# A change to a kernel

A Trainium2 kernel in Tile for eight cores. Each change is traced through the code before it is run; then its result is given, and at the end why.

## The inputs

From the reference program:

~~~python
D_MODEL = 1024
BATCH = 1
SEQ = 1024
DEPTH = 1
CHUNK = 64
SGU_BLOCK = 128
SGU_WIDTH = D_MODEL
SGU_GROUPS = 8
SGU_GROUP_DIM = SGU_WIDTH // SGU_GROUPS
RWKV_HEAD = 64
RWKV_WIDTH = D_MODEL
RWKV_HEADS = RWKV_WIDTH // RWKV_HEAD
DECAY_LORA = max(32, int(round(1.8 * D_MODEL ** 0.5 / 32)) * 32)
ICLR_LORA = max(32, int(round(1.8 * D_MODEL ** 0.5 / 32)) * 32)
GATE_LORA = max(32, int(round(0.6 * D_MODEL ** 0.8 / 32)) * 32)
D_FF = int(round(8 * D_MODEL / 3 / 128)) * 128
CONV_WIDTH = 3
LN_EPS = 1e-5
GN_EPS = 64e-5
ALPHA = (2.0 * DEPTH) ** 0.25
BETA = (8.0 * DEPTH) ** -0.25
SHIFT_W = 3 * RWKV_WIDTH + DECAY_LORA + ICLR_LORA + GATE_LORA
IN_COLS = 2 * SGU_WIDTH + SHIFT_W + 2 * D_MODEL
IN_SPLITS = [SGU_WIDTH, 2 * SGU_WIDTH, 2 * SGU_WIDTH + SHIFT_W]
RWKV_SPLITS = [RWKV_WIDTH, 2 * RWKV_WIDTH, 3 * RWKV_WIDTH, 3 * RWKV_WIDTH + DECAY_LORA,
               3 * RWKV_WIDTH + DECAY_LORA + ICLR_LORA]
_first_inputs = setup_float32
~~~

The reference program's inputs, by name, type and shape, before any split over the cores:

~~~text
x: bfloat16 [1, 1024, 1024]
ln_in_g: bfloat16 [1024]
ln_in_b: bfloat16 [1024]
w_in: bfloat16 [1, 1024, 7456]
b_gate: bfloat16 [1, 2048]
mu_shift: bfloat16 [1, 3360]
sgu_ln_g: bfloat16 [1, 1024]
sgu_ln_b: bfloat16 [1, 1024]
w_s: bfloat16 [1, 8, 128, 128]
b_s: bfloat16 [1, 8, 128]
w0: bfloat16 [1, 1024]
w2: bfloat16 [1, 64, 1024]
a0: bfloat16 [1, 1024]
a2: bfloat16 [1, 64, 1024]
g2: bfloat16 [1, 160, 1024]
k_k: bfloat16 [1, 1024]
k_a: bfloat16 [1, 1024]
r_k: bfloat16 [1, 16, 64]
lnx_g: bfloat16 [1, 1024]
lnx_b: bfloat16 [1, 1024]
w_o: bfloat16 [1, 1024, 1024]
ln1_g: bfloat16 [1, 1024]
ln1_b: bfloat16 [1, 1024]
w_up: bfloat16 [1, 1024, 5376]
conv_w: bfloat16 [1, 3, 2688]
conv_b: bfloat16 [1, 2688]
w_down: bfloat16 [1, 2688, 1024]
ln2_g: bfloat16 [1, 1024]
ln2_b: bfloat16 [1, 1024]
~~~

## The kernel

This version passes the check below. Parts that the changes do not touch are left out, as marked.

~~~python
# ... lines 1 to 3 stand in the diff
BF = mybir.dt.bfloat16
AF = mybir.ActivationFunctionType
ALU = mybir.AluOpType
ALPHA = 2.0 ** 0.25
LN_EPS = 1e-5
GN_EPS = 64e-5
CDEC = 0.6065306597126334
ALL8 = ("core_a", "core_b", "hbm")
NF = 21
DFF = 2688
def input_shard_spec():
    s = {k: (None, ALL8) for k in ("sgu_ln_g", "sgu_ln_b", "w0", "a0", "k_k", "k_a", "lnx_g", "lnx_b")}
    s.update({k: (None, None, ALL8) for k in ("w2", "a2", "g2")})
    s["w_s"] = (None, ALL8, None, None)
# ... lines 18 to 23 stand in the diff
    V, A, G, P, S = nc.vector, nc.scalar, nc.gpsimd, nc.tensor, nc.sync
    groups = [list(range(8))]
    pid_s = S.partition_id()
    def load(o, i):
        return S.dma_start(out=o, in_=i if isinstance(i, bass.AP) else i[tuple(slice(None) for _ in i.shape)])
    import contextlib
    es = contextlib.ExitStack()
    with es:
        cst = es.enter_context(tc.sbuf_pool(name="cst", bufs=1))
        pj = es.enter_context(tc.psum_pool(name="pj", bufs=3))
        pr = es.enter_context(tc.psum_pool(name="pr", bufs=3))
        pz = es.enter_context(tc.psum_pool(name="pz", bufs=2))
        late = es.enter_context(tc.sbuf_pool(name="late", bufs=1))
        ph1 = contextlib.ExitStack()
        wts = ph1.enter_context(tc.sbuf_pool(name="wts", bufs=1))
        per = ph1.enter_context(tc.sbuf_pool(name="per", bufs=1))
        tmp = ph1.enter_context(tc.sbuf_pool(name="tmp", bufs=2))
        def PJ(dt=F32, shape=(128, 512)):
            return pj.tile(list(shape), dt, name="pjt", tag="pj")
        def PR(dt=F32, shape=(128, 512)):
            return pr.tile(list(shape), dt, name="prt", tag="pr")
        def PZ(shape=(128, 64)):
            return pz.tile(list(shape), F32, name="pzt", tag="pz")
        x2 = ins["x"][0]
# ... lines 48 to 68 stand in the diff
        load(pA[5:6, 0:32], ins["mu_shift"][:, 3328:3360])
# ... lines 70 to 110 stand in the diff
            load(dst, src.broadcast_to([128, 1024]))
# ... lines 112 to 186 stand in the diff
                V.bn_stats(st[:, q, :], src[:, q * 512:(q + 1) * 512])
            mv_ = pool.tile([128, 2], F32, name=pfx + "mv")
            V.bn_aggr(mv_[:], st[:].rearrange("p a b -> p (a b)"))
            rs = pool.tile([128, 1], F32, name=pfx + "rs")
# ... lines 191 to 212 stand in the diff
            for k in range(8):
                P.matmul(ps[0:m, :], lhsT=w(k), rhs=xT[:, k, hf * T5:(hf + 1) * T5], start=k == 0, stop=k == 7)
            return ps
        last = {}
        def shift_mix(nm, w, i, hf, m=128):
            ps = proj(w, hf, m)
            o = tmp.tile([128, T5], BF, name="mx_" + nm)
            A.activation(o[0:m, :], ps[0:m, :], AF.Identity, scale=dv[0:m, i:i + 1])
            V.scalar_tensor_tensor(o[0:m, 1:T5], ps[0:m, 0:T5 - 1], pcol[0:m, i:i + 1], o[0:m, 1:T5], op0=ALU.mult, op1=ALU.add)
            if hf == 0:
                lt = per.tile([128, 1], F32, name="lt_" + nm)
                V.tensor_scalar(lt[0:m, :], ps[0:m, T5 - 1:T5], pcol[0:m, i:i + 1], None, op0=ALU.mult)
                last[nm] = lt
            else:
                V.tensor_tensor(o[0:m, 0:1], o[0:m, 0:1], last[nm][0:m, :], op=ALU.add)
            return o
        def c3(t):
            return t.rearrange("p (n t) -> p n t", t=64)
        def blk2(ps, n, lhs, rhs, start=True, stop=True):
            for h in range(2):
                sl = slice(64 * h, 64 * h + 64)
                P.matmul(ps(sl), lhsT=lhs(sl), rhs=rhs(sl), start=start, stop=stop, tile_position=(64 * h, 64 * h))
        Zt = per.tile([128, 17, 64], BF, name="Zt")
        V.memset(Zt[:, 0, :], 0.0)
# ... lines 237 to 276 stand in the diff
            V.tensor_scalar(kr[:], kx[:], C(7), None, op0=ALU.mult)
            sq = tmp.tile([128, T5], BF, name="sq", tag="s", bufs=14)
            A.activation(sq[:], kr[:], AF.Square)
            pss = PZ()
            for n in range(8):
                blk2(lambda s: pss[s, n:n + 1], n, lambda s: sq[s, n * 64:(n + 1) * 64], lambda s: ones1[s, 0:1])
            gam = tmp.tile([128, 8], F32, name="gam")
            V.tensor_scalar(gam[:], pss[:, 0:8], 1e-24, None, op0=ALU.max)
            V.reciprocal(gam[:], gam[:])
            gn = tmp.tile([128, 8], BF, name="gn")
            V.tensor_scalar(gn[:], gam[:], -1.0, None, op0=ALU.mult)
            mg = tmp.tile([128, 8, 2, 64], BF, name="mg", tag="big", bufs=12)
            for e in range(2):
                G.tensor_tensor(mg[:, :, e, :], bc_t(msk[:, e, :]), bc_n(gn[:]), op=ALU.mult)
            AR = tmp.tile([128, 8, 2, 64], BF, name="AR", tag="big", bufs=12)
            V.tensor_tensor(AR[:, :, 0, :], c3(kr[:]), c3(E0[:]), op=ALU.mult)
            ic = tmp.tile([128, T5], BF, name="ic", tag="s", bufs=14)
            V.tensor_scalar(ic[:], tha[:], 0.5, 0.5, op0=ALU.mult, op1=ALU.add)
            be = tmp.tile([128, T5], BF, name="be")
            V.tensor_tensor(be[:], kr[:], ic[:], op=ALU.mult)
            V.tensor_tensor(be[:], be[:], E2[:], op=ALU.mult)
            kf = tmp.tile([128, T5], BF, name="kf", tag="s", bufs=14)
            V.tensor_scalar(kf[:], tha[:], D(7), D(8), op0=ALU.mult, op1=ALU.add)
            kh = tmp.tile([128, T5], BF, name="kh")
# ... lines 301 to 309 stand in the diff
                for q in range(2):
                    ps = PR()
                    for n4 in range(4):
                        n = q * 4 + n4
                        blk2(lambda s: ps[s, n4 * 128:(n4 + 1) * 128], n, lambda s: st_[s, n * 64:(n + 1) * 64], lambda s: AR[s, n, :, :])
# ... lines 315 to 321 stand in the diff
                for n in range(8):
                    blk2(lambda s: ps[s, n * 64:(n + 1) * 64], n, lambda s: src(s, n), lambda s: rhs[s, :])
                return ps
            Rr = tmp.tile([128, 8, 128], BF, name="Rr", tag="big", bufs=12)
            ps = tok(lambda s, n: AR[s, n, 0, :], id64, "a")
            A.activation(Rr[:, :, 0:64], c3(ps[:]), AF.Copy)
            Bt = tmp.tile([128, 8, 64], BF, name="Bt")
            ps = tok(lambda s, n: be[s, n * 64:(n + 1) * 64], id64, "b")
            V.tensor_tensor(Bt[:], c3(ps[:]), bc_n(gn[:]), op=ALU.mult)
            Kt = tmp.tile([128, 8, 64], BF, name="Kt")
            ps = tok(lambda s, n: kt[s, n * 64:(n + 1) * 64], id64, "k")
            A.activation(Kt[:], c3(ps[:]), AF.Copy)
            Vt = tmp.tile([128, 8, 64], BF, name="Vt")
            ps = tok(lambda s, n: vx[s, n * 64:(n + 1) * 64], cmat, "v")
            A.activation(Vt[:], c3(ps[:]), AF.Copy)
            L = tmp.tile([128, 8, 64], BF, name="L")
            ps = tok(lambda s, n: QA[s, n, 0, :], id64, "l")
            A.activation(L[:], c3(ps[:]), AF.Copy)
            ps = PR()
            for n in range(8):
                blk2(lambda s: ps[s, n * 64:(n + 1) * 64], n, lambda s: NA[s, n, 0, :], lambda s: Vt[s, n, :])
# ... lines 343 to 349 stand in the diff
            for l in range(1, 6):
                W = tmp.tile([128, 8, 64], BF, name="W%d" % (l % 2), tag="s", bufs=14)
                ps = PR()
                for n in range(8):
                    blk2(lambda s: ps[s, n * 64:(n + 1) * 64], n, lambda s: L[s, n, :], lambda s: Tt[s, n, :])
                V.tensor_tensor(W[:], c3(ps[:]), bc_t(moff[:, l, :]), op=ALU.mult)
# ... lines 356 to 363 stand in the diff
                    for n in range(8):
                        o_ = lambda s: ps[s, n * 64:(n + 1) * 64]
                        blk2(o_, n, lambda s: W[s, n, :], lambda s: Tm[s, n, :], True, False)
                        blk2(o_, n, lambda s: id64[s, :], lambda s: Tm[s, n, :], False, True)
                    A.activation(Tm2[:], c3(ps[:]), AF.Copy)
                    Tm = Tm2
                Tt = Tt2
            X = tmp.tile([128, 8, 128], BF, name="X", tag="big", bufs=12)
            for q in range(2):
                ps = PR()
                for n4 in range(4):
                    n = q * 4 + n4
                    blk2(lambda s: ps[s, n4 * 128:(n4 + 1) * 128], n, lambda s: Tt[s, n, :], lambda s: Rr[s, n, :])
                A.activation(X[:, q * 4:(q + 1) * 4, :], ps[:].rearrange("p (n e) -> p n e", n=4), AF.Copy)
# ... lines 378 to 385 stand in the diff
                blk2(lambda s: ps[s, n * 64:(n + 1) * 64], n, lambda s: X[s, n, 0:64], lambda s: QA[s, n, 1, :])
            V.tensor_tensor(RA[:], c3(ps[:]), AR[:, :, 1, :], op=ALU.add)
            for n in range(8):
                g = hf * 8 + n
                if g == 15:
                    break
                ps = PZ()
                o_ = lambda s: ps[s, 0:64]
# ... lines 394 to 400 stand in the diff
                blk2(o_, n, lambda s: X[s, n, 64:128], lambda s: QA[s, n, 1, :], True, False)
                blk2(o_, n, lambda s: Vt[s, n, :], lambda s: NA[s, n, 1, :], False, False)
                blk2(o_, n, lambda s: Zt[s, hf * 8 + n, :], lambda s: RA[s, n, :], False, True)
            y = tmp.tile([128, T5], BF, name="y", tag="s", bufs=14)
            A.activation(y[:], psy[:], AF.Copy)
            ysq = tmp.tile([128, T5], BF, name="ysq", tag="s", bufs=14)
            V.tensor_tensor(ysq[:], y[:], y[:], op=ALU.mult)
            psv = PZ()
            for n in range(8):
                blk2(lambda s: psv[s, n:n + 1], n, lambda s: ysq[s, n * 64:(n + 1) * 64], lambda s: ones1[s, 0:1])
            rsd = tmp.tile([128, 8], F32, name="rsd")
# ... lines 412 to 438 stand in the diff
            gg = tmp.tile([128, T5], BF, name="gg", tag="s", bufs=14)
            V.scalar_tensor_tensor(gg[:], tgb[:], 1.0, psg[:], op0=ALU.add, op1=ALU.mult)
            V.tensor_tensor(mixT[:, t0:t0 + T5], y[:], gg[:], op=ALU.mult)
        def sgu_v(hf):
            for q in range(1):
                ps = PJ()
                for b in range(4):
                    blk = hf * 4 + b
                    for k in range(8):
                        P.matmul(ps[:, b * 128:(b + 1) * 128], lhsT=xT[:, k, blk * 128:(blk + 1) * 128], rhs=wp["sv"][:, k, :], start=k == 0, stop=k == 7)
                A.activation(sgv[:, hf * 4:(hf + 1) * 4, :].rearrange("p a b -> p (a b)"), ps[:], AF.Gelu)
                for b in range(4):
                    V.bn_stats(stv[:, hf * 4 + b, :], sgv[:, hf * 4 + b, :])
        def sgu_half(hf, rsv, mvv):
            t0 = hf * T5
            pu = proj(lambda k: wp["u"][:, k, :], hf)
            ug = tmp.tile([128, T5], BF, name="ug", tag="s", bufs=14)
            A.activation(ug[:], pu[:], AF.Gelu)
            pga = proj(lambda k: wp["ga"][:, k, :], hf)
            tga = tmp.tile([128, T5], BF, name="tga", tag="s", bufs=14)
            A.activation(tga[:], pga[:], AF.Tanh, scale=0.5, bias=D(9))
            psz = PJ()
            for b in range(4):
# ... lines 462 to 468 stand in the diff
            V.scalar_tensor_tensor(zz[:], tga[:], 1.0, zz[:], op0=ALU.add, op1=ALU.mult)
            return zz
        wsT = per.tile([128, 128], BF, name="wsT")
        Cz = per.tile([128, 128], F32, name="Cz")
        def sgu_consts():
            ps = PR(BF, (128, 128))
            P.transpose(ps[:], wsr[:], ident[:])
            V.tensor_copy(wsT[:], ps[:])
            V.memset(wsT[64:128, 0:64], 0.0)
            ps = PR(F32, (128, 128))
            P.matmul(ps[:], lhsT=sgb[:], rhs=wsT[:], start=True, stop=False)
# ... lines 480 to 491 stand in the diff
            inc = cc.remote_dma_broadcast_einops(rst[:], stv[:].rearrange("p a b -> p (a b)"), remote_sem=recv, repeat="R p f -> S p R f")
            cc.wait_inc(recv, inc, acquire=[rst[:]])
        mvv = per.tile([128, 8, 2], F32, name="mvv")
        for b in range(8):
            V.bn_aggr(mvv[:, b, :], rst[:, :, b * 6:(b + 1) * 6])
# ... lines 497 to 505 stand in the diff
        G.tensor_tensor(xa[:], xa[:], lnb0[:, 0, :], op=ALU.mult)
        G.tensor_tensor(xa[:], xa[:], lnb0[:, 1, :], op=ALU.add)
        mk = cst.tile([128, 8, 128], BF, name="mk")
        with tc.collective(replica_groups=groups, shared_outs=[mk[:]], sems=1) as cc:
            (recv,) = cc.sems
            inc = cc.remote_dma_broadcast_einops(mk[:], mixT[:].rearrange("p (s f) -> p s f", s=8), remote_sem=recv, rearrange="R p s f -> s p R f")
            cc.wait_inc(recv, inc, acquire=[mk[:]])
        ph1.close()
        per = es.enter_context(tc.sbuf_pool(name="per2", bufs=1, reuse_waits="tile"))
        for c in range(4, 7):
# ... lines 516 to 523 stand in the diff
        tmp = es.enter_context(tc.sbuf_pool(name="tmp2", bufs=3))
        h1 = per.tile([128, 1024], F32, name="h1", tag="hh")
        for c in range(2):
            ps = PJ()
            for k in range(8):
                P.matmul(ps[:], lhsT=mk[:, k, :], rhs=wo[:, k, c * 512:(c + 1) * 512], start=k == 0, stop=k == 7)
            V.scalar_tensor_tensor(h1[:, c * 512:(c + 1) * 512], xa[:, c * 512:(c + 1) * 512], ALPHA, ps[:], op0=ALU.mult, op1=ALU.add)
        mv1, rs1 = ln_stats(h1[:], per, "l1")
        x1n = per.tile([128, 1024], BF, name="x1n")
        V.tensor_scalar(x1n[:], h1[:], mv1[:, 0:1], rs1[:], op0=ALU.subtract, op1=ALU.mult)
        x1T = per.tile([128, 8, 130], BF, name="x1T")
        for q in range(2):
            ps = PR(BF)
            for k4 in range(4):
                k = q * 4 + k4
                P.transpose(ps[:, k4 * 128:(k4 + 1) * 128], x1n[:, k * 128:(k + 1) * 128], ident[:])
            for k4 in range(4):
                k = q * 4 + k4
                if k % 2 == 0:
                    A.activation(x1T[:, k, 2:130], ps[:, k4 * 128:(k4 + 1) * 128], AF.Identity, scale=C(33 + k), bias=C(41 + k))
                else:
                    V.tensor_scalar(x1T[:, k, 2:130], ps[:, k4 * 128:(k4 + 1) * 128], C(33 + k), C(41 + k), op0=ALU.mult, op1=ALU.add)
        hs = per.tile([128, 16], BF, name="hs")
        V.tensor_copy(hs[:].rearrange("p (k t) -> p k t", k=8), x1T[:, :, 128:130])
        hr = per.tile([128, 9, 16], BF, name="hr")
        V.memset(hr[:, 0, :], 0.0)
        with tc.collective(replica_groups=groups, shared_outs=[hr[:, 1:9, :]], sems=1) as cc:
            (recv,) = cc.sems
            inc = cc.remote_dma_broadcast_einops(hr[:, 1:9, :], hs[:], remote_sem=recv, repeat="R p f -> S p R f")
            cc.wait_inc(recv, inc, acquire=[hr[:, 1:9, :]])
        pid_v = V.partition_id()
        V.tensor_copy(x1T[:, :, 0:2], hr[:, bass.ds(pid_v, 1), :].rearrange("p o (k t) -> p (o k) t", k=8))
        x1r = per.tile([128, 1024], F32, name="x1r")
        G.tensor_tensor(x1r[:], x1n[:], lnbc[:, 0, :], op=ALU.mult)
        G.tensor_tensor(x1r[:], x1r[:], lnbc[:, 1, :], op=ALU.add)
        vT = per.tile([128, NF, 128], BF, name="vT")
        hT = per.tile([128, NF, 128], BF, name="hT")
        W_ = lambda i, f: pcb[:, i * NF + f:i * NF + f + 1]
# ... lines 562 to 564 left out
        def val(f):
            ps = PR(F32, (128, 128))
            for k in range(8):
                P.matmul(ps[:], lhsT=wsl(1, f, k), rhs=x1T[:, k, 2:130], start=k == 0, stop=k == 7)
            A.activation(vT[:, f, :], ps[:], AF.Copy)
        def gate(f):
            ps = PJ(F32, (128, 130))
            for k in range(8):
                P.matmul(ps[:], lhsT=wsl(0, f, k), rhs=x1T[:, k, :], start=k == 0, stop=k == 7)
            t = tmp.tile([128, 128], F32, name="cv")
            A.activation(t[:], ps[:, 2:130], AF.Identity, scale=W_(2, f), bias=W_(3, f))
            V.scalar_tensor_tensor(t[:], ps[:, 1:129], W_(1, f), t[:], op0=ALU.mult, op1=ALU.add)
            V.scalar_tensor_tensor(t[:], ps[:, 0:128], W_(0, f), t[:], op0=ALU.mult, op1=ALU.add)
# ... lines 578 to 599 left out
        with tc.collective(replica_groups=groups, shared_outs=[yall[:]], sems=1) as cc:
            (recv,) = cc.sems
            inc = cc.remote_dma_broadcast_einops(yall[:], yo[:], remote_sem=recv, repeat="R p f -> S p R f")
            cc.wait_inc(recv, inc, acquire=[yall[:]])
        S.dma_start(out=out[0].rearrange("(r p) f -> p r f", p=128), in_=yall[:])
~~~

## The check

Each version is built for the chip and then run in the instruction-level simulator with its race detector on. The run must end, and the outputs must be finite and agree with the reference within bounds. A version can fail by a data race, a semaphore race, a deadlock, NaN or inf, wrong values, a read of memory that it has not written, or a refusal by the build. The simulator fills memory that was never written with NaN and refuses most reads of bytes that still belong to an earlier tile. Tile gives a tile its slot at its first write; tiles of one tag take their slots in the order in which the code first writes them, while other ready work may be reordered; a deadlock over slots is found when the kernel is built.

## Change 1, to the kernel above

~~~diff
--- before.py
+++ after.py
@@ -1,3 +1,5 @@
+import numpy as np
+import ml_dtypes
 from concourse import mybir
 import concourse.bass as bass
 F32 = mybir.dt.float32
@@ -18,6 +20,22 @@
     s["b_s"] = (None, ALL8, None)
     s["r_k"] = (None, ALL8, None)
     return s
+def _tables():
+    i = np.arange(128)
+    p, t = i[:, None], i[None, :]
+    same = (p // 64) == (t // 64)
+    s64, t64 = p % 64, np.arange(64)[None, :]
+    cols = [
+        same & (p <= t), same & (p < t),
+        s64 < t64, s64 <= t64,
+        s64 == t64,
+        same,
+        (s64 == t64) - 1.0 / 64,
+    ]
+    for l in range(6):
+        cols.append(((s64 >> (l + 1)) == (t64 >> (l + 1))) & (((s64 >> l) & 1) == 0) & (((t64 >> l) & 1) == 1))
+    cols = [np.broadcast_to(np.asarray(c, dtype=np.float32), (128, c.shape[1])) for c in cols]
+    return np.ascontiguousarray(np.concatenate(cols, 1)).astype(ml_dtypes.bfloat16)
 def kernel(tc, ins, outs):
     nc = tc.nc
     out = outs[0]
@@ -48,21 +66,30 @@
         xall = [tmp.tile([128, 1024], BF, name="xb", tag="big", bufs=12) for _ in range(8)]
         pA = cst.tile([128, 128], BF, name="pA")
         pB = cst.tile([128, 128], BF, name="pB")
-        V.memset(pA[:], 0.0)
-        V.memset(pB[:], 0.0)
+        pC = cst.tile([128, 128], BF, name="pC")
+        pD = cst.tile([128, 128], BF, name="pD")
+        for t in (pA, pD, pC, pB):
+            V.memset(t[:], 0.0)
+        ident = cst.tile([128, 128], BF, name="ident")
+        G.memset(ident[:], 0.0)
+        G.affine_select(out=ident[:], in_=ident[:], pattern=[[1, 128]], compare_op=ALU.not_equal, fill=1.0, base=0, channel_multiplier=-1)
+        nhalf = cst.tile([128, 16], F32, name="nhalf")
+        G.memset(nhalf[:], -0.5)
+        ones1 = cst.tile([128, 128], BF, name="ones1")
+        G.memset(ones1[:], 1.0)
         wi = ins["w_in"][0].rearrange("(k p) c -> p k c", p=128)
-        for b in range(4):
-            load(xall[b][:], x2[b * 128:(b + 1) * 128, :])
-        load(pA[17:25, :], ins["ln_in_g"].rearrange("(a b) -> a b", a=8))
-        load(pA[25:33, :], ins["ln_in_b"].rearrange("(a b) -> a b", a=8))
-        wlora = wts.tile([128, 8, 288], BF, name="wlora")
-        LOFF = 2048 + 3072
-        load(wlora[:], wi[:, :, LOFF:LOFF + 288])
         wp = {}
         def load_w(nm, base):
             t = wts.tile([128, 8, 128], BF, name="w_" + nm)
             load(t[:], wi[:, :, bass.ds(pid_s * 128 + base, 128)])
             wp[nm] = t
+        def xload(b):
+            load(xall[b][:], x2[b * 128:(b + 1) * 128, :])
+        xload(0)
+        load(pD[0:8, :], ins["ln_in_g"].rearrange("(a b) -> a b", a=8))
+        load(pD[8:16, :], ins["ln_in_b"].rearrange("(a b) -> a b", a=8))
+        for b in range(1, 4):
+            xload(b)
         load_w("k", 2048 + 1024)
         load(pA[0:3, :], ins["mu_shift"][0, 0:3072].rearrange("(s c) -> s c", s=3)[:, bass.ds(pid_s * 128, 128)])
         load(pA[3:5, :], ins["mu_shift"][0, 3072:3328].rearrange("(s c) -> s c", s=2))
@@ -70,41 +97,48 @@
         load(pA[6:7, :], ins["a0"])
         load(pA[7:8, :], ins["k_k"])
         load(pA[8:9, :], ins["k_a"])
-        load(pA[9:10, :], ins["r_k"].rearrange("a h c -> a (h c)"))
-        load(pA[10:11, :], ins["lnx_g"])
-        load(pA[11:12, :], ins["lnx_b"])
-        load(pA[12:14, :], ins["b_gate"][0].rearrange("(s c) -> s c", s=2)[:, bass.ds(pid_s * 128, 128)])
-        load(pA[14:15, :], ins["sgu_ln_g"])
-        w2a = cst.tile([65, 128], BF, name="w2a")
-        load(w2a[0:64, :], ins["w2"][0])
-        load(w2a[64:65, :], ins["w0"])
-        a2p = cst.tile([128, 128], BF, name="a2p")
-        V.memset(a2p[0:64, :], 0.0)
-        load(a2p[64:128, :], ins["a2"][0])
         for b in range(4, 8):
-            load(xall[b][:], x2[b * 128:(b + 1) * 128, :])
+            xload(b)
+        wlora = wts.tile([128, 8, 288], BF, name="wlora")
+        LOFF = 2048 + 3072
+        load(wlora[:], wi[:, :, LOFF:LOFF + 288])
         load_w("r", 2048)
         load_w("v", 2048 + 2048)
+        tab = cst.tile([128, 1024], BF, name="tab")
+        load(tab[:], nc.inline_tensor(_tables(), name="tabs"))
+        w2p = cst.tile([128, 128], BF, name="w2p")
+        a2p = cst.tile([128, 128], BF, name="a2p")
+        w0r = cst.tile([1, 128], BF, name="w0r")
+        V.memset(w2p[64:128, :], 0.0)
+        V.memset(a2p[0:64, :], 0.0)
+        load(w2p[0:64, :], ins["w2"][0])
+        load(a2p[64:128, :], ins["a2"][0])
+        load(w0r[:], ins["w0"])
+        load_w("sv", 1024)
+        load_w("gb", 2048 + 3360 + 1024)
+        load_w("u", 0)
+        load_w("ga", 2048 + 3360)
         g2a = cst.tile([128, 128], BF, name="g2a")
         g2b = cst.tile([32, 128], BF, name="g2b")
         load(g2a[:], ins["g2"][0, 0:128, :])
         load(g2b[:], ins["g2"][0, 128:160, :])
-        load_w("sv", 1024)
-        load_w("u", 0)
-        load_w("ga", 2048 + 3360)
-        load_w("gb", 2048 + 3360 + 1024)
+        load(pC[9:10, :], ins["r_k"].rearrange("a h c -> a (h c)"))
+        load(pC[10:11, :], ins["lnx_g"])
+        load(pC[11:12, :], ins["lnx_b"])
+        load(pC[12:14, :], ins["b_gate"][0].rearrange("(s c) -> s c", s=2)[:, bass.ds(pid_s * 128, 128)])
+        load(pC[14:15, :], ins["sgu_ln_g"])
+        load(pC[33:41, :], ins["ln1_g"].rearrange("o (a b) -> (o a) b", a=8))
+        load(pC[41:49, :], ins["ln1_b"].rearrange("o (a b) -> (o a) b", a=8))
         wsr = cst.tile([128, 128], BF, name="wsr")
         load(wsr[:], ins["w_s"][0, 0])
         sgb = cst.tile([128, 128], BF, name="sgb")
         load(sgb[:], ins["sgu_ln_b"][:, :].broadcast_to([128, 128]))
         bsr = cst.tile([1, 128], BF, name="bsr")
         load(bsr[:], ins["b_s"][0])
-        load(pA[33:41, :], ins["ln1_g"].rearrange("o (a b) -> (o a) b", a=8))
-        load(pA[41:49, :], ins["ln1_b"].rearrange("o (a b) -> (o a) b", a=8))
+        load(pB[0:63, :], ins["conv_w"][0].rearrange("w (a b) -> (w a) b", b=128))
+        load(pB[63:84, :], ins["conv_b"].rearrange("o (a b) -> (o a) b", b=128))
         xo = per.tile([128, 1024], BF, name="xo")
         load(xo[:], x2[bass.ds(pid_s * 128, 128), :])
-        load(pB[0:63, :], ins["conv_w"][0].rearrange("w (a b) -> (w a) b", b=128))
-        load(pB[63:84, :], ins["conv_b"].rearrange("o (a b) -> (o a) b", b=128))
         lnb0 = per.tile([128, 2, 1024], BF, name="lnb0")
         def load_bc(dst, nm):
             src = ins[nm].rearrange("(o c) -> o c", o=1) if len(ins[nm].shape) == 1 else ins[nm][:, :]
@@ -112,75 +146,53 @@
         load_bc(lnb0[:, 0, :], "ln_in_g")
         load_bc(lnb0[:, 1, :], "ln_in_b")
         wo = late.tile([128, 8, 1024], BF, name="wo")
-        load(wo[:], ins["w_o"][0].rearrange("(k p) c -> p k c", p=128))
         wur = ins["w_up"][0].rearrange("(k p) c -> p k c", p=128)
         wdr = ins["w_down"][0].rearrange("(f p) c -> p f c", p=128)
+        wor = ins["w_o"][0].rearrange("(k p) c -> p k c", p=128)
         wupt = {}
         FCH = 3
         def load_up(pool, c, hv):
             t = pool.tile([128, 8, FCH * 128], BF, name="wup%d_%d" % (c, hv))
             o = hv * DFF + c * FCH * 128
-            load(t[:], wur[:, :, o:o + FCH * 128])
+            for q in range(2):
+                load(t[:, q * 4:(q + 1) * 4, :], wur[:, q * 4:(q + 1) * 4, o:o + FCH * 128])
             for j in range(FCH):
                 wupt[(hv, c * FCH + j)] = (t, j)
+        for q in range(4):
+            load(wo[:, q * 2:(q + 1) * 2, :], wor[:, q * 2:(q + 1) * 2, :])
         for c in range(4):
             load_up(late, c, 1)
             load_up(late, c, 0)
-        ident = cst.tile([128, 128], BF, name="ident")
-        G.memset(ident[:], 0.0)
-        G.affine_select(out=ident[:], in_=ident[:], pattern=[[1, 128]], compare_op=ALU.not_equal, fill=1.0, base=0, channel_multiplier=-1)
-        full = cst.tile([128, 2, 128], BF, name="full")
-        G.memset(full[:], 1.0)
-        G.affine_select(out=full[:, 0, :], in_=full[:, 0, :], pattern=[[1, 128]], compare_op=ALU.is_gt, fill=0.0, base=0, channel_multiplier=-1)
-        G.affine_select(out=full[:, 1, :], in_=full[:, 1, :], pattern=[[1, 128]], compare_op=ALU.is_ge, fill=0.0, base=0, channel_multiplier=-1)
-        tri = cst.tile([128, 2, 128], BF, name="tri")
-        G.memset(tri[:], 0.0)
-        msk = cst.tile([128, 2, 64], BF, name="msk")
-        id64 = cst.tile([128, 64], BF, name="id64")
-        bone = cst.tile([128, 128], BF, name="bone")
-        V.memset(bone[:], 0.0)
-        for h in range(2):
-            sl = slice(64 * h, 64 * h + 64)
-            V.tensor_copy(tri[sl, 0, sl], full[sl, 1, sl])
-            V.tensor_copy(tri[sl, 1, sl], full[sl, 0, sl])
-            V.tensor_copy(msk[sl, :, :], full[sl, :, sl])
-            V.tensor_copy(id64[sl, :], ident[sl, sl])
-            V.memset(bone[sl, sl], 1.0)
-        cmat = cst.tile([128, 64], BF, name="cmat")
-        V.tensor_scalar(cmat[:], id64[:], -1.0 / 64, None, op0=ALU.add)
-        ones1 = cst.tile([128, 128], BF, name="ones1")
-        V.memset(ones1[:], 1.0)
-        moff = cst.tile([128, 6, 64], BF, name="moff")
-        for l in range(6):
-            B = 2 ** (l + 1)
-            nb = 128 // B
-            mf = tmp.tile([128, 128], BF, name="mf")
-            G.memset(mf[:], 0.0)
-            mv = mf[:].rearrange("p (b w) -> p b w", w=B)[:, :, B // 2:]
-            G.memset(mv, 1.0)
-            G.affine_select(out=mv, in_=mv, pattern=[[-B, nb], [0, B // 2]], compare_op=ALU.is_ge, fill=0.0, base=0, channel_multiplier=1)
-            G.affine_select(out=mv, in_=mv, pattern=[[B, nb], [0, B // 2]], compare_op=ALU.is_ge, fill=0.0, base=B // 2 - 1, channel_multiplier=-1)
-            for h in range(2):
-                sl = slice(64 * h, 64 * h + 64)
-                V.tensor_copy(moff[sl, l, :], mf[sl, sl])
-        nhalf = cst.tile([128, 16], F32, name="nhalf")
-        G.memset(nhalf[:], -0.5)
-        pcol = cst.tile([128, 128], F32, name="pcol")
+        tri = tab[:, 0:256]
+        msk = tab[:, 256:384].rearrange("p (e t) -> p e t", e=2)
+        id64 = tab[:, 384:448]
+        bone = tab[:, 448:576]
+        cmat = tab[:, 576:640]
+        moff = tab[:, 640:1024].rearrange("p (l t) -> p l t", l=6)
+        pcol = cst.tile([128, 64], F32, name="pcol")
+        pcd = cst.tile([128, 16], F32, name="pcd")
         pcb = cst.tile([128, 84], F32, name="pcb")
-        for dst, src, n in ((pcol, pA, 64), (pcb, pB, 84)):
+        dv = cst.tile([128, 16], F32, name="dv")
+        C = lambda i: pcol[:, i:i + 1]
+        D = lambda i: dv[:, i:i + 1]
+        def cols(dst, src, lo, hi):
             ps = PR(BF, (128, 128))
             P.transpose(ps[:], src[:], ident[:])
-            V.tensor_copy(dst[:, 0:n], ps[:, 0:n])
-        C = lambda i: pcol[:, i:i + 1]
-        dv = cst.tile([128, 16], F32, name="dv")
-        V.tensor_scalar(dv[:, 0:6], pcol[:, 0:6], -1.0, 1.0, op0=ALU.mult, op1=ALU.add)
-        V.tensor_scalar(dv[:, 6:7], C(6), 0.5, None, op0=ALU.mult)
-        V.tensor_scalar(dv[:, 7:8], C(8), 0.5, None, op0=ALU.mult)
-        V.tensor_scalar(dv[:, 8:9], C(8), -0.5, 1.0, op0=ALU.mult, op1=ALU.add)
-        V.tensor_scalar(dv[:, 9:11], pcol[:, 12:14], 0.5, None, op0=ALU.mult)
-        V.tensor_scalar(dv[:, 11:12], C(14), 0.5, None, op0=ALU.mult)
-        D = lambda i: dv[:, i:i + 1]
-        xT = per.tile([128, 8, 1024], BF, name="xT")
+            V.tensor_copy(dst[:, lo:hi], ps[:, lo:hi])
+        def cols_A():
+            cols(pcol, pA, 0, 9)
+            V.tensor_scalar(dv[:, 0:6], pcol[:, 0:6], -1.0, 1.0, op0=ALU.mult, op1=ALU.add)
+            V.tensor_scalar(dv[:, 6:7], C(6), 0.5, None, op0=ALU.mult)
+            V.tensor_scalar(dv[:, 7:8], C(8), 0.5, None, op0=ALU.mult)
+            V.tensor_scalar(dv[:, 8:9], C(8), -0.5, 1.0, op0=ALU.mult, op1=ALU.add)
+        def cols_C():
+            cols(pcol, pC, 9, 49)
+            V.tensor_scalar(dv[:, 9:11], pcol[:, 12:14], 0.5, None, op0=ALU.mult)
+            V.tensor_scalar(dv[:, 11:12], C(14), 0.5, None, op0=ALU.mult)
+            cols(pcb, pB, 0, 84)
+        xTp = per.tile([128, 8, 1032], BF, name="xTp")
+        xT = xTp[:, :, 8:1032]
+        V.memset(xTp[:, :, 7:8], 0.0)
         def ln_stats(src, pool, pfx):
             st = pool.tile([128, 2, 6], F32, name=pfx + "st")
             for q in range(2):
@@ -191,22 +203,34 @@
             V.tensor_scalar(rs[:], mv_[:, 1:2], LN_EPS, None, op0=ALU.add)
             G.tensor_tensor(rs[:], rs[:], nhalf[:, 0:1], op=ALU.pow)
             return mv_, rs
+        def ln_stats_act(src, pool, pfx):
+            jk = tmp.tile([128, 1024], BF, name="jk", tag="big", bufs=12)
+            mv_ = pool.tile([128, 2], F32, name=pfx + "mv")
+            A.activation(jk[:], src, AF.Identity, scale=1.0 / 1024, accum_out=mv_[:, 0:1])
+            ng = pool.tile([128, 1], F32, name=pfx + "ng")
+            A.activation(ng[:], mv_[:, 0:1], AF.Copy, scale=-1.0)
+            A.activation(jk[:], src, AF.Square, bias=ng[:], accum_out=mv_[:, 1:2])
+            rs = pool.tile([128, 1], F32, name=pfx + "rs")
+            V.tensor_scalar(rs[:], mv_[:, 1:2], 1.0 / 1024, LN_EPS, op0=ALU.mult, op1=ALU.add)
+            G.tensor_tensor(rs[:], rs[:], nhalf[:, 0:1], op=ALU.pow)
+            return mv_, rs
+        ON_ACT = (1, 3, 5)
         def ln_in_half(hf):
-            xns = []
             for b in range(4):
                 blk = hf * 4 + b
-                mv_, rs = ln_stats(xall[blk][:], tmp, "li%d" % b)
+                mv_, rs = (ln_stats_act if blk in ON_ACT else ln_stats)(xall[blk][:], tmp, "li%d" % b)
                 V.tensor_scalar(xall[blk][:], xall[blk][:], mv_[:, 0:1], rs[:], op0=ALU.subtract, op1=ALU.mult)
-                xns.append(blk)
+            if hf == 0:
+                cols(pcd, pD, 0, 16)
             for k in range(8):
                 ps = PR(BF)
                 for b in range(4):
                     P.transpose(ps[:, b * 128:(b + 1) * 128], xall[hf * 4 + b][:, k * 128:(k + 1) * 128], ident[:])
                 dst = xT[:, k, hf * 512:(hf + 1) * 512]
                 if k % 2 == 0:
-                    A.activation(dst, ps[:], AF.Identity, scale=C(17 + k), bias=C(25 + k))
+                    A.activation(dst, ps[:], AF.Identity, scale=pcd[:, k:k + 1], bias=pcd[:, 8 + k:9 + k])
                 else:
-                    V.tensor_scalar(dst, ps[:], C(17 + k), C(25 + k), op0=ALU.mult, op1=ALU.add)
+                    V.tensor_scalar(dst, ps[:], pcd[:, k:k + 1], pcd[:, 8 + k:9 + k], op0=ALU.mult, op1=ALU.add)
         T5 = 512
         def proj(w, hf, m=128):
             ps = PJ()
@@ -237,40 +261,68 @@
         sgv = per.tile([128, 8, 128], BF, name="sgv")
         stv = per.tile([128, 8, 6], F32, name="stv")
         mixT = per.tile([128, 1024], BF, name="mixT")
-        tw = per.tile([65, 1024], BF, name="tw")
-        V.memset(tw[64:65, :], 1.0)
+        lo = per.tile([128, 3, 128], BF, name="lo")
+        V.memset(lo[:, 2, :], 0.0)
+        lg = per.tile([128, 8, 384], BF, name="lg")
+        pid_p = P.partition_id()
+        def lora_own():
+            for j, (c0, m) in enumerate(((0, 128), (128, 128), (256, 32))):
+                ps = PJ()
+                for k in range(8):
+                    P.matmul(ps[0:m, 0:129], lhsT=wlora[:, k, c0:c0 + m], rhs=xTp[:, k, bass.ds(pid_p * 128 + 7, 129)], start=k == 0, stop=k == 7)
+                t = tmp.tile([128, 128], BF, name="lt")
+                A.activation(t[0:m, :], ps[0:m, 1:129], AF.Identity, scale=dv[0:m, 3 + j:4 + j])
+                V.scalar_tensor_tensor(t[0:m, :], ps[0:m, 0:128], pcol[0:m, 3 + j:4 + j], t[0:m, :], op0=ALU.mult, op1=ALU.add)
+                if j == 0:
+                    A.activation(lo[0:64, 0, :], t[0:64, :], AF.Tanh)
+                    V.tensor_copy(lo[64:128, 0, :], t[64:128, :])
+                else:
+                    A.activation(t[0:m, :], t[0:m, :], AF.Tanh, scale=0.5)
+                    V.tensor_scalar(lo[0:m, j, :], t[0:m, :], 0.25, 0.25, op0=ALU.mult, op1=ALU.add)
+            with tc.collective(replica_groups=groups, shared_outs=[lg[:]], sems=1) as cc:
+                (recv,) = cc.sems
+                inc = cc.remote_dma_broadcast_einops(lg[:], lo[:].rearrange("p a b -> p (a b)"), remote_sem=recv, repeat="R p f -> S p R f")
+                cc.wait_inc(recv, inc, acquire=[lg[:]])
         def bc_t(ap, n=8, w=64):
             return ap.unsqueeze(1).broadcast_to([128, n, w])
         def bc_n(ap, n=8, w=64):
             return ap.unsqueeze(2).broadcast_to([128, n, w])
+        mixed = {}
+        def rkv_proj(hf):
+            for nm, i in (("k", 1), ("r", 0), ("v", 2)):
+                mixed[nm, hf] = shift_mix(nm, lambda k: wp[nm][:, k, :], i, hf)
+        def lgs(hf, j, m=128):
+            return lg[0:m, hf * 4:(hf + 1) * 4, j * 128:(j + 1) * 128]
         def rwkv_half(hf):
             t0 = hf * T5
-            wd = shift_mix("wa", lambda k: wlora[:, k, 0:128], 3, hf)
-            kx = shift_mix("k", lambda k: wp["k"][:, k, :], 1, hf)
-            A.activation(tw[0:64, t0:t0 + T5], wd[0:64, :], AF.Tanh)
+            kx, rx, vx = mixed["k", hf], mixed["r", hf], mixed["v", hf]
             psz = PR()
             for b in range(4):
-                P.matmul(psz[:, b * 128:(b + 1) * 128], lhsT=tw[:, t0 + b * 128:t0 + (b + 1) * 128], rhs=w2a[:], start=True, stop=True)
+                o_ = psz[:, b * 128:(b + 1) * 128]
+                P.matmul(o_, lhsT=lg[:, hf * 4 + b, 0:128], rhs=w2p[:], start=True, stop=False)
+                P.matmul(o_, lhsT=ones1[0:1, :], rhs=w0r[:], start=False, stop=True)
             th = tmp.tile([128, T5], F32, name="th")
             A.activation(th[:], psz[:], AF.Tanh, scale=0.5)
             lw = tmp.tile([128, T5], BF, name="lw", tag="s", bufs=14)
             V.tensor_scalar(lw[:], th[:], 1.0, -0.5 * CDEC, op0=ALU.add, op1=ALU.mult)
-            E1 = tmp.tile([128, T5], F32, name="E1")
+            E1 = tmp.tile([128, T5], BF, name="E1")
             E0 = tmp.tile([128, T5], BF, name="E0", tag="s", bufs=14)
             E2 = tmp.tile([128, T5], BF, name="E2")
+            PC = tmp.tile([128, 8], F32, name="PC")
             for q in range(2):
                 psl = PR()
                 for b in range(2):
                     bb = q * 2 + b
-                    P.matmul(psl[:, b * 256:(b + 1) * 256], lhsT=lw[:, bb * 128:(bb + 1) * 128], rhs=tri[:].rearrange("p a b -> p (a b)"), start=True, stop=True)
+                    P.matmul(psl[:, b * 256:(b + 1) * 256], lhsT=lw[:, bb * 128:(bb + 1) * 128], rhs=tri, start=True, stop=True)
                 pv = psl[:].rearrange("p (b e t) -> p b e t", b=2, e=2)
                 cs = slice(q * 256, (q + 1) * 256)
                 o3 = lambda t: t[:, cs].rearrange("p (b t) -> p b t", b=2)
-                A.activation(o3(E1), pv[:, :, 0, :], AF.Exp)
                 A.activation(o3(E2), pv[:, :, 0, :], AF.Exp, scale=-1.0)
                 A.activation(o3(E0), pv[:, :, 1, :], AF.Exp)
+                A.activation(o3(E1), pv[:, :, 0, :], AF.Exp)
+                A.activation(PC[:, q * 4:(q + 1) * 4].rearrange("p (b e) -> p b e", b=2), pv[:, :, 0, :].rearrange("p b (e t) -> p b e t", e=2)[:, :, :, 63], AF.Exp)
             psa = PR()
-            P.matmul(psa[:], lhsT=a2p[:], rhs=wd[:], start=True, stop=True)
+            P.matmul(psa[:], lhsT=a2p[:], rhs=lgs(hf, 0), start=True, stop=True)
             tha = tmp.tile([128, T5], BF, name="tha", tag="s", bufs=14)
             A.activation(tha[:], psa[:], AF.Tanh, scale=0.5, bias=D(6))
             kr = tmp.tile([128, T5], BF, name="kr", tag="s", bufs=14)
@@ -301,9 +353,7 @@
             V.tensor_tensor(kh[:], kx[:], kf[:], op=ALU.mult)
             kt = tmp.tile([128, T5], BF, name="kt")
             V.tensor_tensor(kt[:], kh[:], E2[:], op=ALU.mult)
-            rx = shift_mix("r", lambda k: wp["r"][:, k, :], 0, hf)
             V.tensor_tensor(AR[:, :, 1, :], c3(rx[:]), c3(E1[:]), op=ALU.mult)
-            vx = shift_mix("v", lambda k: wp["v"][:, k, :], 2, hf)
             QA = tmp.tile([128, 8, 2, 64], BF, name="QA", tag="big", bufs=12)
             NA = tmp.tile([128, 8, 2, 64], BF, name="NA", tag="big", bufs=12)
             for (dst, st_, useg) in ((QA, be, True), (NA, kt, False)):
@@ -315,7 +365,7 @@
                     pv = ps[:].rearrange("p (n e) -> p n e", n=4)
                     dv_ = dst[:, q * 4:(q + 1) * 4].rearrange("p n e t -> p n (e t)")
                     m_ = (mg[:, q * 4:(q + 1) * 4].rearrange("p n e t -> p n (e t)") if useg
-                          else msk[:].rearrange("p e t -> p (e t)").unsqueeze(1).broadcast_to([128, 4, 128]))
+                          else tab[:, 256:384].unsqueeze(1).broadcast_to([128, 4, 128]))
                     V.tensor_tensor(dv_, pv, m_, op=ALU.mult)
             def tok(src, rhs, nm):
                 ps = PR()
@@ -343,7 +393,7 @@
             A.activation(Rr[:, :, 64:128], c3(ps[:]), AF.Copy)
             Tt = tmp.tile([128, 8, 64], BF, name="Tt0", tag="s", bufs=14)
             V.tensor_tensor(Tt[:], QA[:, :, 0, :], bc_t(moff[:, 0, :]), op=ALU.mult)
-            V.tensor_tensor(Tt[:], Tt[:], bc_t(id64[:]), op=ALU.add)
+            V.tensor_tensor(Tt[:], Tt[:], bc_t(id64), op=ALU.add)
             Tm = tmp.tile([128, 8, 64], BF, name="Tm0", tag="s", bufs=14)
             ps = tok(lambda s, n: Tt[s, n, :], id64, "t")
             A.activation(Tm[:], c3(ps[:]), AF.Copy)
@@ -356,8 +406,10 @@
                 Tt2 = tmp.tile([128, 8, 64], BF, name="Tt%d" % (l % 2), tag="s", bufs=14)
                 ps = PR()
                 for n in range(8):
-                    blk2(lambda s: ps[s, n * 64:(n + 1) * 64], n, lambda s: Tm[s, n, :], lambda s: W[s, n, :])
-                V.tensor_tensor(Tt2[:], c3(ps[:]), Tt[:], op=ALU.add)
+                    o_ = lambda s: ps[s, n * 64:(n + 1) * 64]
+                    blk2(o_, n, lambda s: Tm[s, n, :], lambda s: W[s, n, :], True, False)
+                    blk2(o_, n, lambda s: id64[s, :], lambda s: Tt[s, n, :], False, True)
+                A.activation(Tt2[:], c3(ps[:]), AF.Copy)
                 if l < 5:
                     Tm2 = tmp.tile([128, 8, 64], BF, name="Tm%d" % (l % 2), tag="s", bufs=14)
                     ps = PR()
@@ -378,8 +430,10 @@
             MT = tmp.tile([128, 8, 64], BF, name="MT")
             ps = PR()
             for n in range(8):
-                blk2(lambda s: ps[s, n * 64:(n + 1) * 64], n, lambda s: X[s, n, 0:64], lambda s: Bt[s, n, :])
-            V.tensor_tensor(MT[:], c3(ps[:]), bc_t(id64[:]), op=ALU.add)
+                o_ = lambda s: ps[s, n * 64:(n + 1) * 64]
+                blk2(o_, n, lambda s: X[s, n, 0:64], lambda s: Bt[s, n, :], True, False)
+                blk2(o_, n, lambda s: id64[s, :], lambda s: id64[s, :], False, True)
+            A.activation(MT[:], c3(ps[:]), AF.Copy)
             RA = tmp.tile([128, 8, 64], BF, name="RA")
             ps = PR()
             for n in range(8):
@@ -394,7 +448,7 @@
                 blk2(o_, n, lambda s: Bt[s, n, :], lambda s: X[s, n, 64:128], True, False)
                 blk2(o_, n, lambda s: Kt[s, n, :], lambda s: Vt[s, n, :], False, False)
                 blk2(o_, n, lambda s: MT[s, n, :], lambda s: Zt[s, g, :], False, True)
-                V.tensor_scalar(Zt[:, g + 1, :], ps[:, 0:64], E1[:, n * 64 + 63:n * 64 + 64], None, op0=ALU.mult)
+                V.tensor_scalar(Zt[:, g + 1, :], ps[:, 0:64], PC[:, n:n + 1], None, op0=ALU.mult)
             psy = PR()
             for n in range(8):
                 o_ = lambda s: psy[s, n * 64:(n + 1) * 64]
@@ -412,27 +466,21 @@
             V.tensor_scalar(rsd[:], psv[:, 0:8], 1.0 / 64, GN_EPS, op0=ALU.mult, op1=ALU.add)
             G.tensor_tensor(rsd[:], rsd[:], nhalf[:, 0:8], op=ALU.pow)
             Dg = tmp.tile([128, 8, 64], BF, name="Dg", tag="s", bufs=14)
-            V.tensor_tensor(Dg[:], bc_t(id64[:]), bc_n(rsd[:]), op=ALU.mult)
+            V.tensor_tensor(Dg[:], bc_t(id64), bc_n(rsd[:]), op=ALU.mult)
             psr = PR()
-            P.matmul(psr[:], lhsT=bone[:], rhs=Dg[:].rearrange("p a b -> p (a b)"), start=True, stop=True)
+            P.matmul(psr[:], lhsT=bone, rhs=Dg[:].rearrange("p a b -> p (a b)"), start=True, stop=True)
             V.tensor_tensor(y[:], y[:], psr[:], op=ALU.mult)
             V.tensor_scalar(y[:], y[:], C(10), C(11), op0=ALU.mult, op1=ALU.add)
             rkr = tmp.tile([128, T5], BF, name="rkr", tag="s", bufs=14)
             V.scalar_tensor_tensor(rkr[:], rx[:], C(9), kh[:], op0=ALU.mult, op1=ALU.mult)
             psb = PR()
-            P.matmul(psb[:], lhsT=bone[:], rhs=rkr[:], start=True, stop=True)
+            P.matmul(psb[:], lhsT=bone, rhs=rkr[:], start=True, stop=True)
             bn = tmp.tile([128, T5], BF, name="bn", tag="s", bufs=14)
             V.tensor_tensor(bn[:], vx[:], psb[:], op=ALU.mult)
             V.tensor_tensor(y[:], y[:], bn[:], op=ALU.add)
-            gd0 = shift_mix("g0", lambda k: wlora[:, k, 128:256], 4, hf)
-            gd1 = shift_mix("g1", lambda k: wlora[:, k, 256:288], 5, hf, 32)
-            A.activation(gd0[:], gd0[:], AF.Tanh, scale=0.5)
-            A.activation(gd1[0:32, :], gd1[0:32, :], AF.Tanh, scale=0.5)
-            V.tensor_scalar(gd0[:], gd0[:], 0.25, 0.25, op0=ALU.mult, op1=ALU.add)
-            V.tensor_scalar(gd1[0:32, :], gd1[0:32, :], 0.25, 0.25, op0=ALU.mult, op1=ALU.add)
             psg = PR()
-            P.matmul(psg[:], lhsT=g2a[:], rhs=gd0[:], start=True, stop=False)
-            P.matmul(psg[:], lhsT=g2b[:], rhs=gd1[0:32, :], start=False, stop=True)
+            P.matmul(psg[:], lhsT=g2a[:], rhs=lgs(hf, 1), start=True, stop=False)
+            P.matmul(psg[:], lhsT=g2b[:], rhs=lgs(hf, 2, 32), start=False, stop=True)
             pgb = proj(lambda k: wp["gb"][:, k, :], hf)
             tgb = tmp.tile([128, T5], BF, name="tgb", tag="s", bufs=14)
             A.activation(tgb[:], pgb[:], AF.Tanh, scale=0.5, bias=D(10))
@@ -462,7 +510,7 @@
                 blk = hf * 4 + b
                 V.tensor_scalar(sgv[:, blk, :], sgv[:, blk, :], mvv[:, blk, 0:1], rsv[:, blk:blk + 1], op0=ALU.subtract, op1=ALU.mult)
                 P.matmul(psz[:, b * 128:(b + 1) * 128], lhsT=sgv[:, blk, :], rhs=wsT[:], start=True, stop=True)
-            zz = tmp.tile([128, T5], BF, name="zz", tag="s", bufs=14)
+            zz = tmp.tile([128, T5], BF, name="zz")
             V.scalar_tensor_tensor(zz[:].rearrange("p (b t) -> p b t", b=4), psz[:].rearrange("p (b t) -> p b t", b=4), D(11),
                                    Cz[:].unsqueeze(1).broadcast_to([128, 4, 128]), op0=ALU.mult, op1=ALU.add)
             V.tensor_tensor(zz[:], zz[:], ug[:], op=ALU.mult)
@@ -480,12 +528,16 @@
             P.matmul(ps[:], lhsT=ones1[0:1, :], rhs=bsr[:], start=False, stop=True)
             V.tensor_scalar(Cz[:], ps[:], 0.5, None, op0=ALU.mult)
         ln_in_half(0)
+        cols_A()
+        rkv_proj(0)
         ln_in_half(1)
+        lora_own()
+        rkv_proj(1)
+        cols_C()
         rwkv_half(0)
-        rwkv_half(1)
-        sgu_consts()
         sgu_v(0)
         sgu_v(1)
+        sgu_consts()
         rst = per.tile([128, 8, 48], F32, name="rst")
         with tc.collective(replica_groups=groups, shared_outs=[rst[:]], sems=1) as cc:
             (recv,) = cc.sems
@@ -497,9 +549,10 @@
         rsv = per.tile([128, 8], F32, name="rsv")
         V.tensor_scalar(rsv[:], mvv[:, :, 1], LN_EPS, None, op0=ALU.add)
         G.tensor_tensor(rsv[:], rsv[:], nhalf[:, 0:8], op=ALU.pow)
+        zzs = [sgu_half(hf, rsv, mvv) for hf in range(2)]
+        rwkv_half(1)
         for hf in range(2):
-            zz = sgu_half(hf, rsv, mvv)
-            V.tensor_tensor(mixT[:, hf * T5:(hf + 1) * T5], mixT[:, hf * T5:(hf + 1) * T5], zz[:], op=ALU.add)
+            V.tensor_tensor(mixT[:, hf * T5:(hf + 1) * T5], mixT[:, hf * T5:(hf + 1) * T5], zzs[hf][:], op=ALU.add)
         xa = cst.tile([128, 1024], F32, name="xa")
         mvo, rso = ln_stats(xo[:], per, "lo")
         V.tensor_scalar(xa[:], xo[:], mvo[:, 0:1], rso[:], op0=ALU.subtract, op1=ALU.mult)
@@ -516,8 +569,9 @@
             load_up(per, c, 1)
             load_up(per, c, 0)
         wdn = per.tile([128, NF, 1024], BF, name="wdn")
-        for c in range(3):
-            load(wdn[:, c * 7:(c + 1) * 7, :], wdr[:, c * 7:(c + 1) * 7, :])
+        G.tensor_copy(wdn[:, :, 0:1], mk[:, 0, 0:NF].unsqueeze(2))
+        for c in range(7):
+            load(wdn[:, c * 3:(c + 1) * 3, :], wdr[:, c * 3:(c + 1) * 3, :])
         lnbc = per.tile([128, 4, 1024], BF, name="lnbc")
         for i, nm in enumerate(("ln1_g", "ln1_b", "ln2_g", "ln2_b")):
             load_bc(lnbc[:, i, :], nm)
~~~

### Trace

1. The hunks, in order.
   - Imports and `_tables()`: a 128×1024 bf16 constant.
   - Setup: new `pC`, `pD`; `ident`, `nhalf` and `ones1` move up; loads reorder; `tab`, `w2p`, `w0r` appear; `w2a` goes.
   - `load_up` and `wo` loads are split.
   - Mask building by `affine_select` goes; views of `tab` replace it.
   - `pcol` shrinks to 64 columns, `pcd` is new, and `cols_A`/`cols_C` fill the columns. `xT` becomes a view of `xTp`.
   - `ln_stats_act` is new, with `jk` in tag "big".
   - `lora_own` adds `lo`, `lg` and a collective.
   - `rkv_proj` fills `mixed`. `E1` becomes bf16 and `PC` is new.
   - `Tt2` and `MT` add the identity term on the PE.
   - `zz` gets its own tag, the call order changes, and `wdn` gets a Pool write before its loads.

2. Table widths: 128+128+64+64+64+128+64 = 640, plus 6·64 = 1024. The slices 0:256, 256:384, 384:448, 448:576, 576:640 and 640:1024 match. `tri` was `full[...,1]` (p<=t) then `full[...,0]` (p<t); the table gives the same order. `msk` was strict then inclusive, as are `s64 < t64`, `s64 <= t64`. `cmat` diagonal is 63/64, exact in bf16.

3. Are the `moff` masks equal? Old, l=1: B=4, t in the upper two of block b, and p kept where 4b <= p <= 4b+1. New: same s>>2 and t>>2, bit 1 of s zero, bit 1 of t one. These agree. For l=0 it is s even and t=s+1; for l=5, s below 32 and t at least 32. Equal.

4. Views: `id64[s, :]`, `moff[:, l, :]` and `msk[:, e, :]` slice an access pattern on partitions and columns; `lhsT=bone` and `rhs=tri` are plain 2-D. The only writer of these bytes is the `tab` load, which precedes every reader in the code.

5. Parameter columns. `cols_A` writes `pcol` 0:9 from `pA` rows 0 to 8, all still loaded there. `cols_C` writes 9:49 from `pC` rows 9 to 14 and 33 to 48. Are 17 to 32 still read? Those were the input-norm columns; `ln_in_half` now reads `pcd[:, k]` and `pcd[:, 8+k]`, from `pD` rows 0:8 and 8:16. `D(6)` to `D(8)` come from `cols_A`, `D(9)` to `D(11)` from `cols_C`, which runs before `rwkv_half(0)`. `C(9)`, `C(10)`, `C(11)` likewise. Every column read has a writer earlier in the code.

6. `ln_stats_act`: the first accumulation gives sum(x/1024), the mean, into fp32; `ng` is its negative; Square with that bias accumulates the squared deviations; 1/1024 and epsilon follow, then power −0.5. The Trainium skill (ScalarE activation tables) says that the accumulator output adds fp32 results along the free dimension. The bf16 `jk` is junk output, so no sum is taken in low precision.

7. Slots of tag "big": eight `xb`, then `jk` for blocks 1, 3 and 5 make 11 of 12. `mg` takes the twelfth. `AR`, `QA` and the rest need freed slots: each `jk` ends after its Square and each `xb` after its transposes, all before `rwkv_half` in the code. No holder waits on a later tile.

8. `lora_own`: columns pid·128+7 for 129. Core 0 reads 7..135, core 3 reads 391..519, core 7 reads 903..1031 of 1032. Column 7 is written by `V.memset(xTp[:, :, 7:8], 0.0)`; 8 onward by both `ln_in_half` calls, which precede it. Columns 0 to 6 stay unwritten and are never addressed. `ps[0:m, 1:129]` is the own token and `ps[0:m, 0:128]` its predecessor, with `dv`/`pcol` column 3+j: 3, 4, 5, as before. 129 fp32 fit one bank.

9. Is all of `lo` written before it is sent? Block 0: partitions 0:64 by Tanh, 64:128 by copy. Block 1: 0:128. Block 2: memset everywhere, then 0:32. Sent as [128, 384] into `lg` [128, 8, 384], rank r landing at `lg[:, r]`. `wait_inc` with `acquire=[lg[:]]` stands before readers. Rank equals 128-token block, so `lg[:, hf * 4 + b, 0:128]` and `lgs` (m×4×128 = 512 columns) address the right tokens.

10. Decay matmul: rows 64:128 of `lg` block 0 hold the a-path, and `w2p[64:128]` is zero, so they add nothing. The second matmul adds `w0r` through a row of ones, the old row 64 of `tw`. Four groups in one bank run one after another; the PSUM page says that `first_mm` clears bits, not data, so the finished b=0 columns survive b=1's start.

11. `Tt2` and `MT`: each n runs a start pair then an accumulating pair with `id64` as stationary, giving Tm'W + Tt and X'Bt + I. Halves h=0 and h=1 write partitions 0:64 and 64:128, different quadrants, so neither clears the other's bits between its two matmuls.

12. `PC`: index 63 of each 64-run of `pv[:, :, 0, :]` gives a [128, 2, 2] output at q·4 + b·2 + e, which is n. For n=0 old column 63, n=5 old 383, n=7 old 511: same elements, still fp32. `E1` in bf16 now feeds only `AR`, itself bf16; a small rounding.

13. `mixed`: tags `mx_k`, `mx_r`, `mx_v` with two slots each hold halves 0 and 1 together, exactly two allocations. `zz`: two allocations in two slots, both held through `rwkv_half(1)`; being off tag "s", they do not pin its 14. `last[nm]` is written in half 0 before half 1 reads it. Does the reorder upset `mixT`? Both halves are written by `rwkv_half`, and the additions follow both. `Cz` and `wsT` come from `sgu_consts`, before `sgu_half`.

14. `wdn`: Pool writes [128, 21, 1] from SBUF `mk`, legal for Pool. Each load of 3 blocks overlaps column 0 of its blocks, so it is ordered behind the copy, and 7·3 = 21 covers everything. `mk` needs none of these loads, so the sync queue waiting there closes no cycle. The copy is the tile's first write, so the slot wait for the old bytes sits in front of the loads.

15. Space: `per` grows about 128+768+6144−2048 = 4992 bytes; `tmp` loses three `mx_` tags (6144), 2048 of `E1` and `mf`, and gains `zz` 2048 and `lt` 512, net about −6000; `cst` is near level. No growth.

16. Weighing: no certain fault was met. The riskiest new access is the register-offset PE read of `xTp`, closed by the column-7 memset and both `ln_in_half` calls, with the last address 1031. What remains is the builder's acceptance of the inline table and of that dynamic operand, on which nothing printed speaks against. The forecast is a pass.

Verdict before the run: it passes the check (chance of passing: 82 in 100).

### Result

The version passed the check.

## Why change 1 passed

A near version read memory that it had not written, or went out of bounds:

~~~text
concourse.bass_interp.WorkerFailure: Worker process crashed during simulation: 1 (exit code 1), 2 (exit code 1), 3 (exit code 1), 4 (exit code 1), 5 (exit code 1), 6 (exit code 1), 7 (exit code 1), 8 (exit code 1)
Worker 1 raised RuntimeError: Attempt to read data for sbuf tensor dv_243 (id: 52) accessed memory that's uninitialized
(The other workers' errors are in this exception's `raised`, and on stderr.)
~~~

From that version to this one:

~~~diff
--- before.py
+++ after.py
@@ -534,8 +534,8 @@
         lora_own()
         rkv_proj(1)
+        cols_C()
         rwkv_half(0)
         sgu_v(0)
         sgu_v(1)
-        cols_C()
         sgu_consts()
         rst = per.tile([128, 8, 48], F32, name="rst")
~~~

An easy place to break is the parameter columns, which now have two writers. Of `dv`, `cols_A` writes only columns 0 to 8. `cols_C` writes `dv` 9 to 11 and, by `cols(pcol, pC, 9, 49)`, `pcol` 9 to 48. `rwkv_half(0)` reads `D(10)` as the bias of `tgb`, and `C(9)`, `C(10)` and `C(11)` too. The line `cols_C()` in front of `rwkv_half(0)` makes these writes earlier in the code, so Tile makes the reads wait for them.

In the near version `cols_C()` stood after `sgu_v(1)`. A read written before its writer gets no wait for it; the later write only has to wait for the read. The message names `dv_243` as uninitialized. `D(10)` is the one column of 9 to 11 that `rwkv_half(0)` reads; `D(9)` and `D(11)` are read in `sgu_half`, called later still. So the failing read is likely the `tgb` activation, whose other input `pgb` needs only `xT` and the weights. That the `pcol` reads would fail as well is not run.

The rule, a column written in code before it is read, comes from the code's order and the simulator's message. On a chip such a read would take stale bytes as bias (not run).

The trace in hindsight. The forecast was right. Step 5 decided it: it follows `D(9)` to `D(11)` and `C(9)` to `C(11)` to `cols_C`, "which runs before `rwkv_half(0)`", and that is the line whose move made the near version fail. Recounts agree: table width 640 + 384 = 1024; core 7 reads 903 to 1031 of 1032; `per` grows about 128 + 768 + 6144 − 2048 = 4992 bytes; 7 loads of 3 blocks make 21. The pass settles step 16's doubt about the inline table and the register-offset operand as far as the build and simulator go. Step 16 called the `xTp` read the riskiest; the near run shows the `cols_C` order as another tight place.

To carry over. When one setup block is split into several functions that fill columns of a shared tile, list every column each function writes, and check that its call stands before the first call that reads those columns.
